# A change to a kernel

A Trainium2 kernel in raw Bass. Each change is traced through the code before it is run; then its result is given, and at the end why.

## The inputs

From the reference program:

~~~python
D_MODEL = 2048
BATCH = 1
SEQ = 256
DEPTH = 1
GRID_W = 64
WIN_H = 8
WIN_W = 16
Q_BLOCK = 128
HEAD_DIM = 128
NA_WIDTH = D_MODEL // 2
NA_HEADS = NA_WIDTH // HEAD_DIM
SSM_WIDTH = D_MODEL // 4
SSM_CH = 16
SSM_GROUPS = SSM_WIDTH // SSM_CH
SSM_STATE = 64
MEM_WIDTH = D_MODEL // 4
MEM_HEADS = 4
MEM_HEAD_DIM = MEM_WIDTH // MEM_HEADS
N_MEM = 256
MIX_WIDTH = NA_WIDTH + SSM_WIDTH + MEM_WIDTH
IN_WIDTH = 3 * NA_WIDTH + SSM_WIDTH + MEM_WIDTH
D_FF = 4 * D_MODEL
EPS = 1e-6
DT_MIN = 1e-3
DT_MAX = 1e-1
LAM_RE_MAX = -1e-4
_first_inputs = first_inputs
_narrow_inputs = first_inputs
HEAD_DIM_2 = 64
GROUP_HEADS = 8
GROUP_WIDTH = GROUP_HEADS * HEAD_DIM_2
N_GROUPS = 4
MIX_WIDTH_2 = N_GROUPS * GROUP_WIDTH
D_FF_2 = 4 * D_MODEL
NEG_INF = -1e30
BIG = 1e9
MLA_Q_RANK = 384
MLA_KV_RANK = 128
MLA_NOPE = 64
MLA_ROPE = 32
MLA_V = HEAD_DIM_2
ROPE_THETA = 10000.0
NSA_KV_HEADS = 2
NSA_KV_WIDTH = NSA_KV_HEADS * HEAD_DIM_2
NSA_CMP_LEN = 32
NSA_CMP_STRIDE = 16
NSA_TOP_N = 8
def setup_inputs(seed=0):
    out = dict(first_inputs(seed))
    for name, value in second_inputs(seed + 1).items():
        if name != "x":
            out[name + "_2"] = value
    return out
def setup_inputs(seed=0):
    import zlib
    import numpy as np
    out = dict(_drawn_inputs(seed))
    spreads = {}
    factors = {'ssm_lam_re': 64.0,
     'b_glu': 3.181,
     'mla_q_norm_2': 8.0,
     'mla_kv_norm_2': 3.906,
     'fox_b_f_2': 23.344,
     'nsa_cmp_pos_2': 3.379,
     'swa_sinks_2': 8.0,
     'ssm_b_re': 3.49,
     'ssm_b_im': 3.377,
     'ssm_c_re': 3.415,
     'ssm_c_im': 3.537}
    for name, (base, spread) in spreads.items():
        noise = np.random.default_rng([zlib.crc32(name.encode()), seed]).standard_normal(out[name].shape)
        drawn = base * np.exp(spread * noise) if base else spread * noise
        out[name] = __import__('jax').numpy.asarray(drawn.astype(out[name].dtype))
    for name, factor in factors.items():
        out[name] = (out[name] * factor).astype(out[name].dtype)
    return out
~~~

## The kernel

This version passes the check below. Parts that the changes do not touch are left out, as marked.

~~~python
import concourse.bass as bass
from concourse import mybir
from contextlib import ExitStack
import numpy as np
S = 256
P = 128
TT = S // P
D = 2048
KT = D // P
DFF = 4 * D
FT = DFF // P
EPS = 1e-6
NEG = -1e30
GRID_W, WIN_H, WIN_W = 64, 8, 16
RPB_W = 2 * WIN_W - 1
RPB_H = 2 * WIN_H - 1
NA_HEADS, NA_D = 8, 128
MEM_HEADS, MEM_D = 4, 128
# ... lines 19 to 24 stand in the diff
NOPE = 64
CMP_LEN, CMP_STRIDE = 32, 16
NCMP = (S - CMP_LEN) // CMP_STRIDE + 1
BUCKETS, MAX_DIST = 32, 128
SWA_WIN = 128
RING = 4
SPLIT = 2
SLOT = 2048
HALF = SLOT // 2
SK = SLOT // 512
# ... lines 35 to 40 left out
NG = sum(w for _, w in GAINS)
# ... lines 42 to 61 left out
def constants():
# ... lines 63 to 65 left out
    c["iota"] = np.tile(np.arange(S, dtype=f), (P, 1))
# ... lines 67 to 94 left out
class Marks:
    def __init__(self, eng, sem, book):
        self.eng, self.sem, self.book, self.n = eng, sem, book, 0
    def did(self, ins, *name):
        ins.then_inc(self.sem, 1)
        self.n += 1
        if name:
            self.book[name] = self.n
    def own(self):
        self.eng.wait_ge(self.sem, self.n)
def program(nc, A, out, seen, book):
# ... lines 106 to 110 left out
    with ctx:
# ... lines 112 to 119 left out
        scratch = place("scratch", 8192, 2 * SPLIT * SLOT)
        xs_t, meml_t = over("x_split", 16384, 2 * KT * S), over("mem_low", 20480, KT * S)
        xn_t, xl_f = place("x_over_high", 16384, KT * S), place("x_over_low", 20480, KT * S)
        xres_t, mix_t = place("residual", 24576, KT * S), place("mixed", 28672, KT * S)
        mixh_t = over("mem_high", 28672, KT * S)
        region = place("region", 32768, 18784)
        ident, ones, gains = place("ident", 51552, P), place("ones", 51680, S), place("gains", 51936, NG)
        rinv, st = place("rinv", 52120, 4 * S), place("small_stats", 53144, 40)
        ps = ctx.enter_context(nc.psum_tensor("ps", [P, 8, 512], f32))
        t5_dram = nc.dram_tensor("t5_table", (2 * HEADS, 2 * S), f32, kind="Internal")
        def tiles(t, a, n, w=S):
            return t[:, a:a + n * w].rearrange("p (t s) -> p t s", s=w)
        xres, xn, mix = tiles(xres_t, 0, KT), tiles(xn_t, 0, KT), tiles(mix_t, 0, KT)
        xs, meml, mixh = tiles(xs_t, 0, KT, 2 * S), tiles(meml_t, 0, KT), tiles(mixh_t, 0, KT)
        xh, xl = xs[:, :, 0:S], xs[:, :, S:2 * S]
        def R(a, n, w=S):
            return tiles(region, a, n, w)
        def gain(name, i=0):
            c = GCOL[name] + i
            return gains[:, c:c + 1]
        q1, k1, v1 = R(0, 8), R(2048, 8), R(4096, 2, 1024)
        qm, km, vm, ut = R(6144, 4), R(7168, 4), R(8192, 2, 512), R(9216, 4)
# ... lines 142 to 155 stand in the diff
        early_sq, near_sq = R(10496, 8), R(12544, 8)
        ssm = [rinv[:, S + 32 * i:S + 32 * i + 32] for i in range(24)]
        xo, hid_f = R(0, KT), region[:, 0:FT * S]
        ytok, sq_out = R(6144, TT, D), R(10240, 4, D // 2)
        diag = rinv[:, S:2 * S].rearrange("p (t q) -> p t q", t=TT)
        ssq, var, phi, epsilon, ssq_a = (st[:, 2 * i:2 * i + 2] for i in range(5))
        LEFT, RIGHT = slice(0, D // 2), slice(D // 2, D)
        spare = R(4096, KT)
        t5 = R(0, 2 * HEADS, 384)
        hot, t5mask, t5tab = (region[:, 17040 + 512 * i:17552 + 512 * i] for i in range(3))
        sq_, sk_ = R(6144, 4), region[:, 7168:7424]
        nq, nk, nv = R(7424, 4), R(8448, 4), R(9472, 2, 384)
        xtok = mix_t.rearrange("p (t f) -> p t f", t=TT)
# ... lines 169 to 200 left out
        pe_done, act_done, dve_done, pool_done = sem("pe_done"), sem("act_done"), sem("dve_done"), sem("pool_done")
# ... lines 202 to 215 left out
        def at(*name):
            return seen[name] if seen is not None else 1
# ... lines 218 to 235 left out
        def wait_piece(eng, product, t, c):
            if c < 3:
                eng.wait_ge(pe_done, at(product, "piece", t, c))
# ... lines 239 to 307 left out
        def branch(n):
            return mix[:, 4 + n % 4]
# ... lines 310 to 315 left out
        def turned_tiles(x):
            c, r = 0, []
            for kt in range(max(1, x["n"] // P)):
                t0 = next(t for t in range(TT) if x["keys"][t] > P * kt)
# ... lines 320 to 325 stand in the diff
            return ps[:, 7, S * (i % 2):S * (i % 2) + S]
        def pair(b):
            return ps[:, 2 * b:2 * b + 2, :]
        def pair4(b):
# ... lines 330 to 351 left out
        def _(sp):
            state = {"n": 0}
            def load(src, cols=SLOT):
                n = state["n"]
                if n >= RING:
                    if n - RING in SPLIT_OF:
                        sp.wait_ge(split_ready, 2 * (SPLIT_OF[n - RING] + 1))
                    else:
                        sp.wait_ge(pe_done, at("slot", n - RING))
# ... lines 361 to 363 left out
                sp.dma_start(dst, src).then_inc(slot_loaded[n % RING], 16)
# ... lines 365 to 370 left out
            def up(name, w):
                for j in range(BODY):
                    load(rows(w, 512 * (j // 4), 512, SK * (j % 4)))
                n0, k0 = SLOT0[name], SPLIT0[name]
                with sp.Fori(1, FF1_ITERS) as i:
                    for j in range(BODY):
                        sp.wait_ge(split_ready, i * (2 * BODY) + 2 * (k0 + j - RING + 1))
                        kt0 = SK * (j % 4)
                        src = w[kt0 * P:(kt0 + SK) * P, bass.ds(i * 1024 + 512 * (j // 4), 512)]
                        sp.dma_start(ring_slot(n0 + j).rearrange("p (k c) -> p k c", k=SK),
                                     src.rearrange("(k p) c -> p k c", p=P)).then_inc(slot_loaded[(n0 + j) % RING], 16)
                state["n"] = n0 + BODY * FF1_ITERS
            def down(name, w, iters):
                for j in range(BODY):
                    load(w[P * j:P * j + P, :])
                n0, k0 = SLOT0[name], SPLIT0[name]
                with sp.Fori(1, iters) as i:
                    for j in range(BODY):
                        sp.wait_ge(split_ready, i * (2 * BODY) + 2 * (k0 + j - RING + 1))
# ... lines 390 to 405 left out
            sp.dma_start(cd, A["ssm_c"]).then_inc(ssm_loaded, 16)
            sp.dma_start(iota, A["iota"]).then_inc(ssm_loaded, 16)
# ... lines 408 to 430 left out
            sp.dma_start(mix_t[:, 1024:1536], A["block2"][:, 544:1056]).then_inc(blk2_loaded, 16)
            sp.dma_start(mix_t[:, 3328:3584], A["cmp_w2"]).then_inc(blk2_loaded, 16)
            sp.dma_start(mix_t[:, 3584:3648], A["cmp_pos"]).then_inc(blk2_loaded, 16)
# ... lines 434 to 452 left out
            for t, c in OUT_ORDER:
# ... lines 454 to 457 left out
                r = slice(P * t, P * t + P)
                sp.dma_start(out[:, 4 * c:4 * c + 4, r], xn[:, 4 * c:4 * c + 4, r]).then_inc(out_written, 16)
            sp.wait_ge(out_written, len(OUT_ORDER) * 16)
        chunk_rounded, chunk_ready = sem("chunk_rounded"), sem("chunk_ready")
# ... lines 462 to 472 stand in the diff
        def _(pe):
            m = Marks(pe, pe_done, book)
            state = {"n": 0}
# ... lines 476 to 484 left out
            def wide(acc, w, x, kts, kt, cols=4):
                for c in range(cols):
                    last = nc.tensor.matmul(acc[:, c], w[:, P * c:P * c + P], x, start=(kt == 0 and c % 2 == 0),
                                            stop=(kt == kts - 1), skip_group_check=True)
# ... lines 489 to 554 left out
            def up(name, norm_name, product, scaled_by=None, between=None):
                k0, a0 = SPLIT0[name], ACC0[name]
                def body(i, first=False):
                    if first:
                        first_columns(product, scaled_by)
                    for j in range(BODY):
# ... lines 561 to 565 left out
                        for q in range(SK):
# ... lines 567 to 582 left out
                            for c in range(4):
                                o, w = hidden_ps(g)[:, c], slice(P * c, P * c + P)
                                nc.tensor.matmul(o, wh[:, q, w], xs[:, kt], start=(kt == 0), stop=False, skip_group_check=True)
                                last = nc.tensor.matmul(o[:, 0:S], wl[:, q, w], xh[:, kt], start=False, stop=(kt == KT - 1),
                                                        skip_group_check=True)
# ... lines 588 to 595 left out
            def down(name, iters, norm_name=None):
                k0, a0 = SPLIT0[name], ACC0[name]
# ... lines 598 to 676 left out
            def norm(name, sq, groups, bank=4):
                for g, parts_ in enumerate(groups):
                    for i, (t, ready) in enumerate(parts_):
                        pe.wait_ge(*ready)
# ... lines 681 to 712 stand in the diff
                if i == 0:
                    pe.wait_ge(dve_done, at("yev", CHUNKS - 1))
                if i >= 2:
                    pe.wait_ge(dve_done, at("scaled", i - 2))
# ... lines 717 to 719 left out
            def turn1(i):
# ... lines 721 to 723 left out
                for kt, t0, c0 in turned_tiles(x):
                    for t in range(t0, TT):
                        c = c0 + P * (t - t0)
                        last = nc.tensor.transpose(turned_ps(i)[:, c:c + P], p[:, S * t + P * kt:S * t + P * kt + P], ident[:, :])
                m.did(last, "turned", i)
            def value1(i):
# ... lines 730 to 733 left out
                if i == MEM_HEADS:
                    pe.wait_ge(act_done, at("evac", "v0"))
# ... lines 736 to 822 left out
            def duo_scores(p):
                x = duos[p]
                n = x["n"]
                for t, _, w in KEYS2:
# ... lines 827 to 830 left out
                    if x["extra"]:
                        rows = [slice(64 * a, 64 * a + 8) for a in range(2)]
                        col = [ident[64 * a:64 * a + 8, 64 * a + h:64 * a + h + 1] for a, h in enumerate(x["heads"])]
# ... lines 834 to 836 left out
            def duo_turn(p):
# ... lines 838 to 840 left out
                for a in range(2):
                    for kt, t, c in turns_of(x):
                        k0 = (KEYS2[t][1] if n == S else n * t) + P * kt
                        last = nc.tensor.transpose(ps[0:w, 6 + a, c:c + P], prob2[:, p % 2, a, k0:k0 + w], ident[:, :])
                m.did(last, "turned2", p)
            def duo_value(p):
                x = duos[p]
                w = min(P, x["n"])
                turns = turns_of(x)
# ... lines 850 to 855 left out
            def duo_step(p):
# ... lines 857 to 866 left out
                for first, group_name in ((FOX0 + 3, "fva"), (FOX0 + 5, "fvb")):
                    if p == first:
                        pe.wait_ge(act_done, at("evac", group_name))
# ... lines 870 to 875 left out
                if p == SWA0:
                    pe.wait_ge(act_done, at("evac", "sq"))
# ... lines 878 to 886 left out
                if j == 1:
                    folded_sums("x", x_sq, 5)
            group3("memv", "mem", mixh, meml, "tall", after=x_sums)
# ... lines 890 to 905 stand in the diff
                    ssm_y(Y_AFTER[k])
                if k in UNITS_AFTER:
                    attend1(UNITS_AFTER[k])
# ... lines 909 to 915 left out
            for g in ("q0", "k0", "qm", "q1", "k1"):
# ... lines 917 to 922 left out
            def dense(name, form="wide", width=512, sk=SK, after=None):
                b = DENSE2.index(name)
                if b >= 2:
                    pe.wait_ge(act_done, at("evac", DENSE2[b - 2]))
# ... lines 927 to 959 left out
            def queries_turned(b):
                name = ("uqa", "uqb")[b]
                pe.wait_ge(act_done, at("evac", name))
# ... lines 963 to 966 left out
            def keys(b):
                pe.wait_ge(act_done, at("evac", ("uqar", "uqbr")[b]))
# ... lines 969 to 972 left out
            def latent(kt):
# ... lines 974 to 987 left out
                if kt == 12:
                    pe.wait_ge(act_done, at("evac", "kna"))
                    m.did(tall(pair(3), raw("ukv")[:, 512:1024], mix[:, 3], 1, 0), "slot", SLOT0["ukv"])
                    book["acc", "mv"] = m.n
                if kt == 14:
                    pe.wait_ge(dve_done, at("small_scaled"))
                    pe.wait_ge(act_done, at("evac", "knb"))
# ... lines 995 to 998 left out
            def compress(b, part):
                name = ("cmpk", "cmpv")[b]
                if part == 0:
                    pe.wait_ge(dve_done, at("kcp", b))
                    pe.wait_ge(act_done, at(*(("gates",) if b else ("evac", "mv"))))
# ... lines 1004 to 1031 left out
            pe.wait_ge(act_done, at("evac", "cmpv2"))
            for g in WOVEN:
                def duos_after(kt, g=g):
                    sk = KT // len(WOVEN[g])
                    j, q = kt // sk, kt % sk
                    ticks = TICKS[g, j]
# ... lines 1038 to 1041 left out
                    if g == "fva" and kt == 8:
                        pe.wait_ge(act_done, at("evac", "fk"))
# ... lines 1044 to 1084 left out
        def _(act):
# ... lines 1086 to 1112 left out
            def row_copy(name, product, t, c, squared):
                wait_piece(act, product, t, c)
                src = piece_ps(product, t, c)
# ... lines 1116 to 1145 left out
            def round_slot(name, j, i=0, cols=SLOT):
# ... lines 1147 to 1150 left out
                for h in range(2):
                    r = slice(cols // 2 * h, cols // 2 * (h + 1))
                    nc.scalar.activation(split_slot(wh_t, k)[:, r], ring_slot(n)[:, r], ACT.Copy).then_inc(rounded, 1)
            def round_part(name, j, h):
# ... lines 1155 to 1162 left out
                nc.scalar.activation(split_slot(wh_t, k)[:, r], ring_slot(n)[:, r], ACT.Copy).then_inc(rounded, 1)
# ... lines 1164 to 1167 left out
            def acc_done(name):
# ... lines 1169 to 1171 left out
                else:
                    act.wait_ge(pe_done, at("acc", name))
            def evac(name, dst, src=None, bias=None):
                acc_done(name)
                src = acc4(name) if src is None else src
                nc.scalar.activation(dst, src, ACT.Copy).then_inc(acc_freed, 1)
                act.wait_ge(acc_freed, ACC0[name] + (2 if name == "v1" else 1))
                m.own()
                m.did(nc.scalar.activation(st[:, 36:37], onec, ACT.Copy), "evac", name)
            def evac_hidden(name, g, i=0):
                act.wait_ge(split_used, i * BODY + (SPLIT0[name] + 4 * (g + 1)))
                act.wait_ge(gains_loaded, 16)
                nc.scalar.activation(cut(hid_f, i, 1024 * g, 2048, 1024).rearrange("p (c s) -> p c s", s=S), hidden_ps(g)[:, :, S:2 * S],
                                     ACT.Copy).then_inc(hidden_low, 1)
# ... lines 1186 to 1188 left out
            def t5_read(chunks):
                act.wait_ge(chunk_ready, chunks)
                act.wait_ge(t5_out, 16)
                src = bass.AP(t5_dram.ap().tensor, 1, [[1, P], [2 * S, 2 * HEADS], [1, 384]])
                act.dma_start(t5, src).then_inc(t5_loaded, 16)
            def residual_row(t):
                act.wait_ge(pe_done, at("residual_turned", t))
                for half, side in enumerate((LEFT, RIGHT)):
                    src = ps[:, 4 + 2 * half:6 + 2 * half, :].rearrange("p b c -> p (b c)")
# ... lines 1198 to 1203 left out
            def final_out(t, c):
                act.wait_ge(pe_done, at("final", "turned", t, c))
# ... lines 1206 to 1223 left out
            def chunk(name, q, i=0):
# ... lines 1225 to 1231 left out
                nc.scalar.activation(xh[:, 4 * (q % 2):4 * (q % 2) + 4],
                                     cut(hid_f, i, 1024 * q, 2048, 1024).rearrange("p (t s) -> p t s", s=S), ACT.Copy).then_inc(chunk_rounded, 1)
# ... lines 1234 to 1259 left out
            def turned1(i):
                act.wait_ge(pe_done, at("turned", i))
                if i >= 2:
                    act.wait_ge(pe_done, at("value", i - 2))
                m.did(nc.scalar.activation(units[i]["probTs"][:, i % 2, :], turned_ps(i), ACT.Copy), "probT", i)
            def outs1(i):
                act.wait_ge(pe_done, at("value", i))
# ... lines 1267 to 1274 left out
            def round_half(name, j, h):
                n, k = SLOT0[name] + j, SPLIT0[name] + j
                if h == 0:
                    act.wait_ge(slot_loaded[n % RING], 16 * (n // RING + 1))
                    act.wait_ge(split_used, k - SPLIT + 1)
                r = slice(HALF * h, HALF * (h + 1))
                nc.scalar.activation(split_slot(wh_t, k)[:, r], ring_slot(n)[:, r], ACT.Copy).then_inc(rounded, 1)
            def duo_back(p):
                if 0 <= p - 2 < ND:
                    x = duos[p - 2]
                    act.wait_ge(pe_done, at("turned2", p - 2))
                    w, c = min(P, x["n"]), P * len(turns_of(x))
                    m.did(nc.scalar.activation(probT2[0:w, :, 0:c], ps[0:w, 6:8, 0:c], ACT.Copy), "probT2", p - 2)
                if 0 <= p - 3 < ND:
                    d = p - 3
                    kind, n = duos[d]["outs"]
                    act.wait_ge(pe_done, at("value2", d))
# ... lines 1292 to 1318 left out
            act.dma_start(ident[:, :], A["ident"]).then_inc(ident_loaded, 16)
# ... lines 1320 to 1342 left out
            dt, mag, s1, c1 = ssm[3], ssm[4], ssm[5], ssm[6]
# ... lines 1344 to 1352 left out
            for t in range(TT):
                last = nc.scalar.activation(vm[:, t], accs("memv")[:, t], ACT.Copy, scale=var[:, t:t + 1])
# ... lines 1355 to 1359 left out
            m.did(nc.scalar.activation(st[:, 36:37], onec, ACT.Copy), "evac", "memv")
            def tables(i):
                act.wait_ge(pool_done, at("turns", i))
# ... lines 1363 to 1366 left out
                m.did(nc.scalar.activation(sinb[i % 2], turns, ACT.Sin, scale=6.283185))
                m.did(nc.scalar.activation(cosb[i % 2], turns, ACT.Abs), "turned_in", i)
                m.own()
# ... lines 1370 to 1376 stand in the diff
                rpb = A["na_rpb"]
                for r in range(S // GRID_W):
                    for rk in range(S // GRID_W):
# ... lines 1380 to 1411 stand in the diff
            evac("v0", v1[:, :, 0:512], accs("v0"))
            attend1(3)
            attend1(4)
            act.wait_ge(pe_done, at("acc", "glu"))
# ... lines 1416 to 1424 left out
            m.did(nc.scalar.activation(st[:, 36:37], onec, ACT.Copy), "glu_gate")
            attend1(5)
            act.wait_ge(dve_done, at("ssm_out"))
            square("ssmn", mix[:, 8:12], early_sq)
# ... lines 1429 to 1435 left out
            act.wait_ge(pe_done, at("slot", SLOT0["v1b"]))
# ... lines 1437 to 1521 left out
            act.wait_ge(pe_done, at("gates_turned"))
# ... lines 1523 to 1526 left out
            for b, name in enumerate(("cmpk", "cmpv")):
                act.wait_ge(pe_done, at("acc", name))
                if b:
                    act.wait_ge(pe_done, at("acc", "cmpk2"))
                m.did(nc.scalar.activation(ch[0:64, 0], pair(3 - b)[0:64, 0, 0:NCMP], ACT.Copy))
                m.did(nc.scalar.activation(ch[64:128, 0], pair(3 - b)[64:128, 1, 0:NCMP], ACT.Copy), "evac", name)
# ... lines 1533 to 1540 left out
            evac2("nq", nq, pair4(0))
            homes = {"sq": (sq_, pair4(1)), "fq": (fq, pair4(0)), "fk": (fk, pair4(1)),
                     "fva": (fv[:, :, 0:256], pair(0)[:, :, 0:256]), "fvb": (fv[:, :, 256:512], pair(1)[:, :, 0:256])}
            act.wait_ge(dve_done, at("ready2"))
# ... lines 1545 to 1558 stand in the diff
                    duo_exps(p)
                    if p == SWA0 + 3:
                        square("latent", mix[:, 0:4], xo[:, 0:4])
                    if p == FOX0:
                        root("latent", 1)
                    if p == FOX0 + 1:
                        act.wait_ge(dve_done, at("branches", 3))
                        m.did(nc.scalar.activation(xo[:, 4:8], mix[:, 8:12], ACT.Square), "window", "sq", 0)
                    if p == FOX0 + 2:
                        m.own()
                        m.did(nc.scalar.activation(xo[:, 8:12], mix[:, 12:16], ACT.Square), "window", "sq", 1)
# ... lines 1570 to 1600 left out
        @block.gpsimd
        def _(pool):
            m = Marks(pool, pool_done, book)
            MAGIC = 12582912.0
# ... lines 1605 to 1613 stand in the diff
                m.own()
                m.did(nc.gpsimd.tensor_scalar(tmpb, tmpb, MAGIC, MAGIC, ALU.add, ALU.subtract))
                m.did(nc.gpsimd.tensor_tensor(turns, time, col(10), ALU.mult))
                m.own()
                m.did(nc.gpsimd.tensor_tensor(turns, turns, tmpb, ALU.subtract))
                m.own()
                m.did(nc.gpsimd.tensor_tensor(tmpb, time, col(11), ALU.mult))
                m.own()
                m.did(nc.gpsimd.tensor_tensor(turns, turns, tmpb, ALU.add))
                m.own()
                m.did(nc.gpsimd.tensor_scalar(turns, turns, 0.5, -0.5, ALU.min, ALU.max), "turns", i)
# ... lines 1625 to 1643 left out
        def _(dve):
            m = Marks(dve, dve_done, book)
            V = nc.vector
            def tt(o, a, b, op, *name):
                m.did(V.tensor_tensor(o, a, b, op), *name)
# ... lines 1649 to 1659 left out
            def token_factor(name):
                dve.wait_ge(pe_done, at(name, "sum"))
# ... lines 1662 to 1721 left out
            def final_out(t, c):
                dve.wait_ge(pe_done, at("final", "turned", t, c))
                g = gains[:, GCOL["final"] + 4 * c:GCOL["final"] + 4 * c + 4].unsqueeze(2).to_broadcast([P, 4, P])
                m.did(V.tensor_tensor(xn[:, 4 * c:4 * c + 4, P * t:P * t + P], turned_bank(t, c), g, ALU.mult), "final", "out", t, c)
            def residual_gained(name, col, then=None, bank=0):
                for kt in range(KT):
                    dve.wait_ge(pe_done, at(name, "column", kt | 1))
# ... lines 1729 to 1733 left out
            def residual(name, then=None):
                for kt in range(0, KT, 2):
                    dve.wait_ge(pe_done, at(name, "column", kt + 1))
                    r = slice(kt, kt + 2)
                    src = ps[:, kt // 2 % 4, :].rearrange("p (t s) -> p t s", s=S)
# ... lines 1739 to 1746 left out
            def moments(name, dims, bank=4):
                dve.wait_ge(pe_done, at(name, "sum"))
# ... lines 1749 to 1756 left out
            def moment(name, row, d, got):
                dve.wait_ge(pe_done, at(name, "sum"))
# ... lines 1759 to 1783 left out
            def slot_half(name, j, h, i=0, cols=SLOT):
# ... lines 1785 to 1787 left out
                V.tensor_tensor(split_slot(wl_t, k)[:, r], ring_slot(n)[:, r], split_slot(wh_t, k)[:, r].bitcast(f32),
                                ALU.subtract).then_inc(split_ready, 1)
# ... lines 1790 to 1807 left out
            def t5_mask():
                dve.wait_ge(t5_in, 48)
                dve.wait_ge(pe_done, at("t5_table"))
# ... lines 1811 to 1844 left out
            def down(name, pending):
                def chunk(q, i=0):
                    r = slice(4 * (q % 2), 4 * (q % 2) + 4)
                    dve.wait_ge(chunk_rounded, i * 2 + (CHUNK0[name] + q + 1))
                    V.tensor_tensor(xl[:, r], cut(hid_f, i, 1024 * q, 2048, 1024).rearrange("p (t s) -> p t s", s=S), xh[:, r].bitcast(f32),
                                    ALU.subtract).then_inc(chunk_ready, 1)
# ... lines 1851 to 1872 left out
            def scale1(i):
                x = units[i]
                r = i % 4
                dve.wait_ge(pe_done, at("scores", i))
                if i >= 3:
                    dve.wait_ge(pe_done, at("turned", i - 3))
# ... lines 1879 to 1905 left out
            def low_half(name, j, h):
# ... lines 1907 to 1909 left out
                V.tensor_tensor(split_slot(wl_t, k)[:, r], ring_slot(n)[:, r], split_slot(wh_t, k)[:, r].bitcast(f32),
                                ALU.subtract).then_inc(split_ready, 1)
            def duo_scale(p, negsink):
                x, r = duos[p], p % 2
                n = x["n"]
                dve.wait_ge(pe_done, at("scores2", p))
# ... lines 1916 to 1996 left out
            dve.wait_ge(pe_done, at("mem", "sum"))
# ... lines 1998 to 2007 left out
            V.tensor_tensor(km, acc4("memk"), rinv[:, 0:S].unsqueeze(1).to_broadcast([P, 4, S]), ALU.mult).then_inc(acc_freed, 1)
# ... lines 2009 to 2016 left out
            lr, li, dt, mag, s1, c1 = ssm[0], ssm[1], ssm[3], ssm[4], ssm[5], ssm[6]
            lrdt, f, af, fhi, flo, th, nn, a1, a2, a3, wr, wi = ssm[7:19]
            MAGIC = 12582912.0
            ts = lambda o, a, x, y, p, q=None: m.did(V.tensor_scalar(o, a, x, y, p, q) if q is not None else V.tensor_scalar(o, a, x, None, p))
# ... lines 2021 to 2025 left out
            ts(nn, th, float(np.float32(1 / (2 * np.pi))), MAGIC, ALU.mult, ALU.add)
            m.own()
            ts(nn, nn, MAGIC, None, ALU.subtract)
# ... lines 2029 to 2035 left out
            ts(f, th, float(np.float32(1 / (2 * np.pi))), None, ALU.mult)
            m.own()
            ts(f, f, 0.5, -0.5, ALU.min, ALU.max)
            m.own()
            m.did(V.scalar_tensor_tensor(af, f, -1.0, f, ALU.mult, ALU.max))
            ts(fhi, f, 192.0, 192.0, ALU.add, ALU.subtract)
# ... lines 2042 to 2051 stand in the diff
            tt(nn, nn, th, ALU.add)
            m.own()
            m.did(V.reciprocal(nn, nn))
            tt(wr, a1, lr, ALU.mult)
            tt(th, a2, li, ALU.mult)
            tt(wi, a2, lr, ALU.mult)
            tt(a3, a1, li, ALU.mult)
            m.own()
            tt(wr, wr, th, ALU.add)
            tt(wi, wi, a3, ALU.subtract)
            m.own()
            tt(wr, wr, nn, ALU.mult)
            tt(wi, wi, nn, ALU.mult)
# ... lines 2065 to 2071 stand in the diff
            tt(x2, bre, wide32(wi), ALU.mult)
            m.own()
# ... lines 2074 to 2089 stand in the diff
                else:
                    tt(o, yp[:, ::-1], o, ALU.add, "yev", i)
            flat = lambda a: a.rearrange("p t s -> p (t s)")
            decays(0)
# ... lines 2094 to 2105 stand in the diff
                tt(gr, ta, tb, ALU.add)
                m.own()
                tt(ta, bui, cs, ALU.mult)
                tt(tb, bur, sn, ALU.mult, "read", i)
                m.own()
                tt(gi, ta, tb, ALU.subtract)
                m.own()
                if i:
                    dve.wait_ge(act_done, at("decay", i))
                for g in (gr, gi):
                    m.did(V.tensor_tensor_scan(flat(g), decay_f, flat(g), 0.0, ALU.mult, ALU.add), "scanned", i)
                if i:
                    yev(i - 1)
                m.own()
                tt(ta, cs, gr, ALU.mult)
                m.did(V.scalar_tensor_tensor(tb, sn, -1.0, gi, ALU.mult, ALU.mult))
# ... lines 2122 to 2127 stand in the diff
            tt(ga, y, y, ALU.mult)
            m.own()
            ts(ga, ga, 0.044715, 1.0, ALU.mult, ALU.add)
            m.own()
# ... lines 2132 to 2136 left out
            ts(ga, ga, 0.5, None, ALU.mult)
            book["gelu",] = m.n
            ts(gc[:, :, 0:1], gains[:, GCOL["b_glu"]:GCOL["b_glu"] + 4].unsqueeze(2), 0.5, None, ALU.mult)
            book["half_b",] = m.n
# ... lines 2141 to 2188 left out
            dve.wait_ge(pe_done, at("attn2", "sum"))
# ... lines 2190 to 2196 left out
            dve.wait_ge(act_done, at("evac", "mla_c"))
            tt(mix[:, 0:4], mix[:, 0:4], by_keys(4), ALU.mult, "mla_scaled")
            ts(by_query, by_token, HD ** -0.5, None, ALU.mult)
            dve.wait_ge(act_done, at("evac", "small"))
# ... lines 2201 to 2222 left out
            dve.wait_ge(act_done, at("evac", "nk"))
            tt(nk, nk, by_keys(4), ALU.mult)
            m.own()
            for b in range(2):
                src = nk[:, b]
# ... lines 2228 to 2232 left out
            for b, name in enumerate(("uqar", "uqbr")):
                dve.wait_ge(act_done, at("evac", name))
# ... lines 2235 to 2243 left out
            dve.wait_ge(act_done, at("evac", "small"))
            r32 = slice(64, 96)
            tmp = kper
            dve.wait_ge(act_done, at("evac", "kper"))
# ... lines 2248 to 2254 left out
            for b, name in enumerate(("cmpk", "cmpv")):
                dve.wait_ge(act_done, at("evac", name))
# ... lines 2257 to 2276 left out
            for (g, j), (nxt, q) in zip(WOVEN_SLOTS, AHEAD):
                ticks = TICKS[g, j]
                for slot, name, x in ((("sq", 1), "nq", nq), (("fk", 1), "fq", fq), (("fva", 0), "fk", fk)):
                    if (g, j) == slot:
                        dve.wait_ge(act_done, at("evac", name))
# ... lines 2282 to 2326 left out
def pack(inputs):
# ... lines 2328 to 2343 left out
    bd, cd = np.zeros((2, 2, 16, 2, ST, 2, CH), f), np.zeros((2, 2, 16, 2, ST, 2, CH), f)
    for i, part in enumerate(("re", "im")):
# ... lines 2346 to 2393 left out
~~~

## The check

Each version is built for the chip and then run in the instruction-level simulator with its race detector on. The run must end, and the outputs must be finite and agree with the reference within bounds. A version can fail by a data race, a semaphore race, a deadlock, NaN or inf, wrong values, a read of memory that it has not written, or a refusal by the build. The simulator fills memory that was never written with NaN and refuses most reads of bytes that still belong to an earlier tile. The race detector takes semaphore waits and drains, with what follows from them, as order. Queue order serves between TensorE's matmuls and transposes, except in the row-tile case below; on another engine it does not order a compute instruction's write after an earlier compute instruction's read, whatever the distance. It also counts as data races, when nothing orders them, two engines on one PSUM bank and 32-partition quadrant, reads included; two matmuls from different row tiles of one tiling mode into one bank and quadrant; and two Pool instructions in which different Q7 cores both read or both write the same 16 partitions, the cores being counted from each operand's start partition. A wait on an engine's compute instruction covers its earlier compute instructions. Most reads of SBUF or PSUM bytes last written under another tensor's name are refused, padding included.

## Change 1, to the kernel above

~~~diff
--- before.py
+++ after.py
@@ -19,6 +19,7 @@
 GROUPS, CH, ST = 32, 16, 64
 SSM_W = 512
 CHUNKS = 8
+HT = S // 2
 LAM_MAX = -1e-4
 HEADS, HD = 8, 64
 ROPE = 32
@@ -142,14 +143,15 @@
         mem_sq, mem_f, x_sq = R(0, KT), R(4096, KT), R(14592, KT)
         iota = region[:, 10240:10496]
         bbarT, cd, bd = R(10496, 16, P), R(12544, 64, 32), R(8192, 64, 32)
-        bt = [R(1024 * i, 32, 32) for i in range(4)]
-        cosb = [R(14592, 4), R(15616, 4)]
-        sinb = [R(16640, 4), R(17664, 4)]
-        gre, gim, t2b, tmpb = (tiles(scratch, 1024 * i, 4) for i in range(4))
+        bt = [R(1024 * i, 32, 32) for i in range(6)]
+        cosb = [R(14592, 4, HT), R(15104, 4, HT)]
+        sinb = [R(15616, 4, HT), R(16128, 4, HT)]
+        bbarE, cdE = tiles(scratch, 4096, 16, P), tiles(scratch, 6144, 64, 32)
         ga, gb, gc = R(17152, 4), R(10496, 4), region[:, 11520:11524].unsqueeze(2)
-        decay, t1b, turns = mix[:, 0:4], mix[:, 4:8], mix[:, 12:16]
-        decay_f = mix_t[:, 0:1024]
-        rotated = [(t1b, t2b, gre, gim), tuple(tiles(scratch, 4096 + 1024 * i, 4) for i in range(4))]
+        decay, tmpb, turns = tiles(mix_t, 0, 4, HT), tiles(mix_t, 1024, 4, HT), tiles(mix_t, 3072, 4, HT)
+        decay_f = mix_t[:, 0:4 * HT]
+        same_step = mix_t[:, 2048 - 256:2048].rearrange("p (i c) -> p i c", c=32)
+        rotated = [tuple(tiles(scratch, 2048 * b + 512 * i, 4, HT) for i in range(4)) for b in range(2)]
         na_bias = tiles(xl_f, 0, 8, 512)
         na_mask = v1[:, 0, 512:1024]
         prob1, probT1 = R(14592, 3, 512), R(16128, 2, 512)
@@ -320,6 +322,8 @@
                 r.append((kt, t0, c))
                 c += S - P * t0
             return r
+        def y_ps(i):
+            return ps[:, 5 + i % 2, S:2 * S]
         def turned_ps(i):
             return ps[:, 6, :]
         def out_ps(i):
@@ -462,11 +466,10 @@
         CHUNK0 = {"ff2_1": 0, "ff2_2": FT // 4}
         HIDDEN0 = {"ff1_1": 0, "ff1_2": FT // 4}
         GAINS_OF = {"mlp": "mlp_pre"}
-        PERIOD = 11
-        Y_AFTER = {18 + PERIOD * i: i for i in range(CHUNKS - 1)}
-        Y_AFTER[89] = CHUNKS - 1
-        BU_AFTER = {21 + PERIOD * i: i + 2 for i in range(CHUNKS - 2)}
-        BU_AFTER[0], BU_AFTER[8] = 0, 1
+        PERIOD = 5
+        TURN_AFTER = 0
+        BU_AFTER = {3 + PERIOD * i: i for i in range(CHUNKS)}
+        Y_AFTER = {8 + PERIOD * i: i for i in range(CHUNKS)}
         UNITS_AFTER = {90 + 2 * i: i for i in range(11)}
         GLU_AFTER, SSM_SUM_AFTER, MEM_SUM_AFTER = 99, 105, 109
         @block.tensor
@@ -681,32 +684,54 @@
                         last = nc.tensor.matmul(ps[:, bank + g // 2, S * (g % 2):S * (g % 2) + S], ones[:, 0:P], sq[:, t],
                                                 start=(i == 0), stop=(i == len(parts_) - 1))
                 m.did(last, name, "sum")
+            def turn_inputs(which):
+                for part, src in enumerate(bt[2:4] if which == 0 else bt[4:6]):
+                    src = src.rearrange("p t s -> p (t s)")
+                    for k in range(8):
+                        o = 8 * part + k
+                        last = nc.tensor.transpose(ps[:, 4 + o // 4, P * (o % 4):P * (o % 4) + P], src[:, P * k:P * k + P], ident[:, :])
+                m.did(last, "bbar_turned", which)
+            def step_products():
+                for i in range(CHUNKS):
+                    for q in range(2):
+                        for j in range(4):
+                            k = 4 * i + j
+                            last = nc.tensor.matmul(ps[32 * j:32 * j + 32, 4, 256 + 32 * i:288 + 32 * i], bt[2 + q][:, k], cd[:, 32 * q + k],
+                                                    start=(q == 0), stop=(q == 1), skip_group_check=True)
+                m.did(last, "same_step")
+            def by_step(i, odd):
+                x = ut[:, i % 4] if i < 4 else ut[:, i % 4, ::-1]
+                return x[:, odd::2]
             def bu(i):
                 if i == 0:
-                    pe.wait_ge(act_done, at("bbarT"))
+                    pe.wait_ge(act_done, at("bbarT", 1))
                     pe.wait_ge(act_done, at("evac", "u"))
-                if i == 1:
-                    pe.wait_ge(dve_done, at("read", 0))
-                if i >= 2:
-                    pe.wait_ge(dve_done, at("yev", i - 2))
-                d, jt = i // 4, i % 4
-                x = ut[:, jt] if d == 0 else ut[:, jt, ::-1]
+                else:
+                    pe.wait_ge(dve_done, at("read", i - 1))
                 for part in range(2):
-                    for j in range(4):
-                        r = slice(32 * j, 32 * j + 32)
-                        last = nc.tensor.matmul(ps[:, 4 + j, S * part:S * part + S], bbarT[r, 8 * part + i, :], x[r],
-                                                start=True, stop=True, tile_position=(32 * j, 0))
+                    for odd, w in enumerate((bbarE, bbarT)):
+                        for j in range(4):
+                            r = slice(32 * j, 32 * j + 32)
+                            last = nc.tensor.matmul(ps[:, 4 + j, HT * part:HT * part + HT], w[r, 8 * part + i, :], by_step(i, odd)[r],
+                                                    start=(odd == 0), stop=(odd == 1), tile_position=(32 * j, 0), skip_group_check=True)
                 m.did(last, "bu", i)
             def ssm_y(i):
                 pe.wait_ge(dve_done, at("h", i))
-                if i + 1 < CHUNKS:
-                    pe.wait_ge(dve_done, at("read", i + 1))
-                else:
-                    pe.wait_ge(dve_done, at("yev", i - 1))
-                for q, (c, x) in enumerate(zip((0, 0, 32, 32), rotated[i % 2])):
-                    for j in range(4):
-                        last = nc.tensor.matmul(ps[32 * j:32 * j + 32, 4, 0:S], cd[:, c + 4 * i + j], x[:, j], start=(q == 0),
-                                                stop=(q == 3), skip_group_check=True)
+                if i == 0:
+                    pe.wait_ge(act_done, at("same_step"))
+                    pe.wait_ge(dve_done, at("cd_stepped"))
+                if i >= 2:
+                    pe.wait_ge(dve_done, at("yev", i - 2))
+                for j in range(4):
+                    r = slice(32 * j, 32 * j + 32)
+                    nc.tensor.matmul(y_ps(i)[r, 0::2], same_step[r, i], by_step(i, 0)[r], start=True, stop=False,
+                                     tile_position=(32 * j, 32 * j), skip_group_check=True)
+                for w, t0, n in ((cdE, 2, HT - 1), (cd, 1, HT)):
+                    for q, (c, x) in enumerate(zip((0, 0, 32, 32), rotated[i % 2])):
+                        for j in range(4):
+                            r = slice(32 * j, 32 * j + 32)
+                            last = nc.tensor.matmul(y_ps(i)[r, t0::2], w[:, c + 4 * i + j], x[:, j, 0:n], start=False,
+                                                    stop=(q == 3), skip_group_check=True)
                 m.did(last, "y", i)
             def score1(i):
                 x = units[i]
@@ -890,16 +915,18 @@
             group("u", xn, ready="x")
             pe.wait_ge(dve_done, at("bbar"))
             pe.wait_ge(dve_done, at("x", "sumread"))
-            for part, src in enumerate((bt[2], bt[3])):
-                src = src.rearrange("p t s -> p (t s)")
-                for k in range(8):
-                    o = 8 * part + k
-                    last = nc.tensor.transpose(ps[:, 4 + o // 4, P * (o % 4):P * (o % 4) + P], src[:, P * k:P * k + P], ident[:, :])
-            m.did(last, "bbar_turned")
+            turn_inputs(0)
             state["k"] = 0
             def steps():
                 k = state["k"]
                 state["k"] += 1
+                if k == TURN_AFTER:
+                    pe.wait_ge(act_done, at("bbarT", 0))
+                    pe.wait_ge(dve_done, at("bbar_stepped"))
+                    turn_inputs(1)
+                if k == TURN_AFTER + 1:
+                    pe.wait_ge(act_done, at("bbarT", 1))
+                    step_products()
                 if k in BU_AFTER:
                     bu(BU_AFTER[k])
                 if k in Y_AFTER:
@@ -1370,7 +1397,7 @@
                 m.did(nc.scalar.activation(cosb[i % 2], cosb[i % 2], ACT.Sin, scale=-6.283185, bias=halfpi), "tables", i)
             def decays(i):
                 act.wait_ge(dve_done, at("scanned", i - 1))
-                m.did(nc.scalar.activation(decay[:, :, 1:S], ssm[4][:, 4 * i:4 * i + 4].unsqueeze(2).to_broadcast([P, 4, S - 1]),
+                m.did(nc.scalar.activation(decay[:, :, 1:HT], ssm[19][:, 4 * i:4 * i + 4].unsqueeze(2).to_broadcast([P, 4, HT - 1]),
                                            ACT.Copy), "decay", i)
             def na_loads():
                 act.dma_start(na_mask, A["na_mask"]).then_inc(na_loaded, 16)
@@ -1380,32 +1407,38 @@
                         src = bass.AP(rpb.tensor, (rk - r + WIN_H - 1) * RPB_W + WIN_W - 1, [[NA_HEADS * RPB_H * RPB_W - 1, GRID_W], [RPB_H * RPB_W, NA_HEADS], [1, GRID_W]])
                         c0 = S * (r // 2) + GRID_W * rk
                         act.dma_start(na_bias[64 * (r % 2):64 * (r % 2) + 64, :, c0:c0 + GRID_W], src).then_inc(na_loaded, 16)
+            def inputs_turned(which):
+                act.wait_ge(pe_done, at("bbar_turned", which))
+                m.did(nc.scalar.activation((bbarE if which else bbarT).rearrange("p a s -> p (a s)"),
+                                           ps[:, 4:8, :].rearrange("p b c -> p (b c)"), ACT.Copy), "bbarT", which)
+            evac("u", ut)
+            inputs_turned(0)
             tables(0)
-            evac("u", ut)
-            act.wait_ge(pe_done, at("bbar_turned"))
-            m.did(nc.scalar.activation(bbarT.rearrange("p a s -> p (a s)"), ps[:, 4:8, :].rearrange("p b c -> p (b c)"), ACT.Copy), "bbarT")
+            inputs_turned(1)
+            act.wait_ge(pe_done, at("same_step"))
+            m.did(nc.scalar.activation(same_step.rearrange("p i c -> p (i c)"), ps[:, 4, 256:512], ACT.Copy), "same_step")
             tables(1)
             decays(1)
             tables(2)
-            evac("q0", q1[:, 0:4])
             decays(2)
             tables(3)
-            evac("k0", k1[:, 0:4])
-            na_loads()
+            evac("q0", q1[:, 0:4])
             decays(3)
             tables(4)
             decays(4)
             tables(5)
-            evac("qm", qm)
             decays(5)
             tables(6)
-            evac("q1", q1[:, 4:8])
+            evac("k0", k1[:, 0:4])
             decays(6)
             tables(7)
+            na_loads()
             decays(7)
-            evac("k1", k1[:, 4:8])
             act.wait_ge(dve_done, at("gelu_in"))
             m.did(nc.scalar.activation(gb, gb, ACT.Tanh, scale=0.7978845608028654), "gelu_tanh")
+            evac("qm", qm)
+            evac("q1", q1[:, 4:8])
+            evac("k1", k1[:, 4:8])
             attend1(0)
             attend1(1)
             attend1(2)
@@ -1545,14 +1578,14 @@
             for (g, j), (nxt, q) in zip(WOVEN_SLOTS, AHEAD):
                 ticks = TICKS[g, j]
                 for c, p in enumerate(ticks):
-                    if len(ticks) == 1:
-                        for h in (0, 1):
-                            round_half(nxt, q, h)
                     if c == 0 and j == 0 and g in DONE_BY:
                         done = DONE_BY[g]
                         if done == "fq":
                             act.wait_ge(pe_done, at("scores2", NSA0 - 1))
                         (evac_rows if done == "fva" else evac2)(done, *homes[done])
+                    if len(ticks) == 1:
+                        for h in (0, 1):
+                            round_half(nxt, q, h)
                     duo_back(p)
                     if len(ticks) == 2:
                         round_half(nxt, q, c)
@@ -1605,9 +1638,9 @@
             pool.wait_ge(dve_done, at("frac"))
             pool.wait_ge(ssm_loaded, 64)
             pool.wait_ge(split_used, SPLIT0["memv"] + 4)
-            time = iota.unsqueeze(1).to_broadcast([P, 4, S])
+            time = iota[:, 0:S:2].unsqueeze(1).to_broadcast([P, 4, HT])
             for i in range(CHUNKS):
-                col = lambda k: ssm[k][:, 4 * i:4 * i + 4].unsqueeze(2).to_broadcast([P, 4, S])
+                col = lambda k: ssm[k][:, 4 * i:4 * i + 4].unsqueeze(2).to_broadcast([P, 4, HT])
                 if i:
                     pool.wait_ge(act_done, at("turned_in", i - 1))
                 m.did(nc.gpsimd.tensor_tensor(tmpb, time, col(8), ALU.mult))
@@ -2042,10 +2075,12 @@
             m.own()
             tt(flo, f, fhi, ALU.subtract, "frac")
             dve.wait_ge(act_done, at("sc1"))
-            tt(a1, mag, c1, ALU.mult)
+            mag2, step_re, step_im = ssm[19], ssm[20], a2
+            tt(step_re, mag, c1, ALU.mult)
             tt(a2, mag, s1, ALU.mult)
-            m.own()
-            ts(a1, a1, -1.0, None, ALU.add)
+            tt(mag2, mag, mag, ALU.mult)
+            m.own()
+            ts(a1, step_re, -1.0, None, ALU.add)
             tt(nn, lr, lr, ALU.mult)
             tt(th, li, li, ALU.mult)
             m.own()
@@ -2065,7 +2100,7 @@
             m.own()
             wide32 = lambda a: a.unsqueeze(2).to_broadcast([P, 32, 32])
             bre, bim = bd[:, 0:32], bd[:, 32:64]
-            x1, x2, br, bi = bt
+            x1, x2, br, bi, er, ei = bt
             tt(br, bre, wide32(wr), ALU.mult)
             tt(x1, bim, wide32(wi), ALU.mult)
             tt(bi, bim, wide32(wr), ALU.mult)
@@ -2074,16 +2109,25 @@
             tt(br, br, x1, ALU.subtract)
             tt(bi, bi, x2, ALU.add, "bbar")
             ts(cd[:, 32:64], cd[:, 32:64], -1.0, None, ALU.mult)
+            def stepped(out, a, b, sign):
+                tt(x1, a, wide32(step_re), ALU.mult)
+                tt(x2, b, wide32(step_im), ALU.mult)
+                m.own()
+                tt(out, x1, x2, ALU.add if sign > 0 else ALU.subtract, "bbar_stepped")
+                m.own()
+            m.own()
+            stepped(er, br, bi, -1)
+            stepped(ei, bi, br, 1)
             dve.wait_ge(split_used, SPLIT0["memv"] + 4)
             def decays(i):
-                m.did(V.tensor_copy(decay, mag[:, 4 * i:4 * i + 4].unsqueeze(2).to_broadcast([P, 4, S])))
+                m.did(V.tensor_copy(decay, mag2[:, 4 * i:4 * i + 4].unsqueeze(2).to_broadcast([P, 4, HT])))
                 m.own()
                 m.did(V.memset(decay[:, :, 0:1], 0.0))
             def yev(i):
                 d, jt = i // 4, i % 4
                 dve.wait_ge(pe_done, at("y", i))
                 m.own()
-                yp = ps[:, 4, 0:S]
+                yp = y_ps(i)
                 o = mix[:, 8 + jt]
                 if d == 0:
                     m.did(V.scalar_tensor_tensor(o, ut[:, jt], gain("ssm_d", jt), yp, ALU.mult, ALU.add), "yev", i)
@@ -2094,12 +2138,10 @@
             for i in range(CHUNKS):
                 cs, sn = cosb[i % 2], sinb[i % 2]
                 ta, tb, gr, gi = rotated[i % 2]
-                bur, bui = ps[:, 4:8, 0:S], ps[:, 4:8, S:2 * S]
+                bur, bui = ps[:, 4:8, 0:HT], ps[:, 4:8, HT:2 * HT]
                 dve.wait_ge(pe_done, at("bu", i))
                 m.own()
                 dve.wait_ge(act_done, at("tables", i))
-                if i == 0:
-                    dve.wait_ge(act_done, at("bbarT"))
                 tt(ta, bur, cs, ALU.mult)
                 tt(tb, bui, sn, ALU.mult)
                 m.own()
@@ -2122,6 +2164,10 @@
                 m.own()
                 tt(gr, sn, gr, ALU.mult)
                 tt(gi, cs, gi, ALU.mult, "h", i)
+                if i == 0:
+                    stepped(cdE[:, 0:32], cd[:, 0:32], cd[:, 32:64], 1)
+                    stepped(cdE[:, 32:64], cd[:, 32:64], cd[:, 0:32], -1)
+                    book["cd_stepped",] = m.n
             yev(CHUNKS - 1)
             y = mix[:, 8:12]
             m.own()
~~~

### Trace

1. The hunks in order.
- `HT = S // 2` gives 128.
- `bt` grows from 4 to 6 tiles (region 0 to 6144). `cosb` and `sinb` move to region 14592 to 16640 at half width. `bbarE` and `cdE` sit in scratch 4096 to 8192. `decay`, `tmpb` and `turns` are halved. `same_step` is mix_t 1792 to 2048. `rotated` uses scratch 0 to 4096.
- `y_ps(i)` is bank 5 + i % 2, columns 256 to 512.
- The schedule becomes `PERIOD = 5`: bu(i) at step 3 + 5i, y(i) at step 8 + 5i.
- PE: `turn_inputs`, `step_products` (bank 4, columns 256 to 512), a two-term `bu`, and a new `ssm_y`, with changed waits.
- ACT: half-width decays, `inputs_turned`, the `same_step` copy, evacuations moved; in the woven loop `round_half` moves after the evacuation.
- Pool: time is `iota[:, 0:S:2]`.
- DVE: `mag2`, `step_re`, `step_im`, `stepped`, half-width reads, `cd_stepped`.

2. Layout. Each rotated tile is 4 × 128 = 512 wide. Set 0 takes 0 to 2048 and set 1 takes 2048 to 4096, so `bbarE` at 4096 to 6144 and `cdE` at 6144 to 8192 are clear of both. In mix_t, decay is 0 to 512, tmpb 1024 to 1536, same_step 1792 to 2048, and turns 3072 to 3584. `yev` writes mix 8 to 11, which is 2048 to 3072. None of these overlap. cosb ends at 15616, where sinb begins.

3. Algebra. Is the two-step recurrence right? The new bu adds bbarE times the even inputs to bbarT times the odd inputs, so the scan over pairs gives the state at odd times with decay mag². Odd outputs use cd from column 1 with n = 128. Even outputs from 2 use cdE with n = 127, plus same_step on all evens. At t = 0 only same_step contributes, which is right from a zero state. step_re and step_im are mag·c1 and mag·s1. `step_im` is a2, and the printed lines after it only read a2. The signs in cdE follow from `cd[:, 32:64]` already being negated: c_re·re + (−c_im)·im, and (−c_im)·re − c_re·im. Both are right.

4. Accumulation bits in y. The first writes are the same_step matmuls with `start=True` on even columns of quadrant j. The PSUM page of the Trainium skill says such a flag clears the whole bank on the written quadrants. The odd columns then meet clear bits and overwrite, and the even ones accumulate. The four row tiles go to four different quadrants, so no two row tiles share a bank and quadrant here. In bu, row tile j owns bank 4 + j alone. In part 1, the start clears bits of part 0, whose group has already ended. This is correct.

5. Setup order. `turn_inputs(1)` waits for `bbarT, 0`, so ACT has finished reading banks 4 to 7, and for `bbar_stepped`, which covers er, ei and the negated cd. `step_products` at k = 1 waits for `bbarT, 1` and then writes bank 4. ACT waits for `same_step` on pe_done, then runs the copy reading `ps[:, 4, 256:512]`.
Who holds PE back during that read? At k = 3, bu(0) waits for `at("bbarT", 1)` and `at("evac", "u")`. Both precede the same_step copy on ACT. bu(0), j = 0, then writes `ps[:, 4, 0:256]` across all partitions. The columns differ but the bank and quadrants are the same. `pe.wait_ge(act_done, at("same_step"))` stands only in `ssm_y(0)` at k = 8. The printed waits leave the ACT read and bu(0) unordered. Between k = 1 and k = 3 are the q0 group's matmuls, whose lines are omitted. Rounding on ACT queued after the copy might order it indirectly, so this place is probable rather than closed.

6. The steady loop. Trip k = 8: `steps` runs bu(1) first, waiting for `read, 0`, then ssm_y(0), waiting for `h, 0`, same_step and cd_stepped. DVE after `h, 0` does the stepped products, then for i = 1 waits for `bu, 1` and the tables. It then reads `ps[:, 4:8, 0:HT]` and the other half, which covers banks 4 to 7. ssm_y(0) writes bank 5, columns 256 to 512. What orders those? PE waits for nothing past cd_stepped. DVE waits for bu(1), issued before y(0). DVE's wait on `y, 0` comes only in `yev(0)`, after the scan of i = 1, behind these reads. The removed line `pe.wait_ge(dve_done, at("read", i + 1))` was the one that put y(i) after the reads. Disjoint columns do not help, since a bank collision goes by bank and quadrant. This is unordered from printed lines, for both engines.

7. Middle trip, i = 3. bu(4) at k = 23 waits for `read, 3` and writes banks 4 to 7. DVE, after `read, 3` and the scan, runs `yev(2)`, which reads y_ps(2) in bank 5, columns 256 to 512. The old wait on `yev, i-2` in bu is gone, and y(i)'s own `yev, i-2` comes after bu in the step. So bu(4) can write bank 5 during yev(2)'s read. At the last pair, y(7) at k = 43 waits for h(7), with no bu after it, so only the last trip is free of the first form.

8. Could some hidden wait close step 6? Both functions are printed whole, and `steps` runs bu then ssm_y with nothing between them. On DVE, from `h, 0` to the reads of bu(1), the only printed waits on other engines are on `bu, 1` and the tables. The tables for chunk 1 are issued before decays(1) and do not depend on y(0). No path remains.

9. Hang check. The qm group begins at k = 32. If it waits for q0's evacuation, that follows decays(2) and tables(3), which need bu up to 1 and y(0); all are issued by k = 8. k0's evacuation follows tables(6), which needs h(4), hence bu(4) and y(3), both at k = 23, before q1 at 48. qm's evacuation needs y(7) at k = 43, before k1 at 64. No cycle shows. The exact accumulator waits are left out.

10. Remaining places. Pool keeps one output per instruction with waits between; `turned_in` still guards turns. The woven swap moves a rounding behind an evacuation and adds no access. The `decay` write by ACT waits for `scanned`.

11. Weighing. The arithmetic and the layout hold. The fault met on every schedule is the missing order between PE's y(i) or bu(i+1) writes and DVE's reads in banks 5 and 6, with the bank 4 copy against bu(0) likely before it. The forecast is a PSUM bank conflict reported as a data race.

Verdict before the run: it fails with a data race (chance of passing: 5 in 100).

### Result

The version deadlocked.

~~~text
DeadlockException: Deadlock detected!
simulate(): machine quiescent with 54 timeline(s) still parked — deadlock:
  core 0 I-10188: parked on SemWait { wait: SyncWait { sync_type: semaphore, id: 100, ant_name: Some("pe_done"), wait_mode: sem_ge_imm, wait_value: Some(11), wait_reg: None }, receive_overhead_ns: 11 }
  core 0 I-108: parked on SemWait { wait: SyncWait { sync_type: semaphore, id: 100, ant_name: Some("pe_done"), wait_mode: sem_ge_imm, wait_value: Some(10), wait_reg: None }, receive_overhead_ns: 0 }
  core 0 I-1151: parked on SemWait { wait: SyncWait { sync_type: semaphore, id: 102, ant_name: Some("dve_done"), wait_mode: sem_ge_imm, wait_value: Some(107), wait_reg: None }, receive_overhead_ns: 29 }
~~~

## Trying a fix

The message, cut to three of 54 waits, parks one on `dve_done` 107 and two on `pe_done`, 11 and 10. `Marks.did` keeps one count per name, so the last writer wins. `stepped`, added by the change, books "bbar_stepped" four times, the last after `h, 0`. PE waits for that count at k = 0, before `bu(0)`, while DVE needs `bu, 0`: a cycle. The wait for 107 is likely this one. A repair must book the name after `ei`. The same slip: PE and ACT both book "same_step", so ACT's wait on `pe_done` takes ACT's count; PE's mark needs its own name. Behind the deadlock stand the races of steps 5 to 7: `bu(0)` needs ACT's copy, `bu(i)` needs `yev, i-2`, and `ssm_y(i)` needs `read, i+1`.

~~~diff
--- before.py
+++ after.py
@@ -699,5 +699,5 @@
                             last = nc.tensor.matmul(ps[32 * j:32 * j + 32, 4, 256 + 32 * i:288 + 32 * i], bt[2 + q][:, k], cd[:, 32 * q + k],
                                                     start=(q == 0), stop=(q == 1), skip_group_check=True)
-                m.did(last, "same_step")
+                m.did(last, "step_products")
             def by_step(i, odd):
                 x = ut[:, i % 4] if i < 4 else ut[:, i % 4, ::-1]
@@ -705,8 +705,10 @@
             def bu(i):
                 if i == 0:
-                    pe.wait_ge(act_done, at("bbarT", 1))
+                    pe.wait_ge(act_done, at("same_step"))
                     pe.wait_ge(act_done, at("evac", "u"))
                 else:
                     pe.wait_ge(dve_done, at("read", i - 1))
+                if i >= 2:
+                    pe.wait_ge(dve_done, at("yev", i - 2))
                 for part in range(2):
                     for odd, w in enumerate((bbarE, bbarT)):
@@ -721,6 +723,6 @@
                     pe.wait_ge(act_done, at("same_step"))
                     pe.wait_ge(dve_done, at("cd_stepped"))
-                if i >= 2:
-                    pe.wait_ge(dve_done, at("yev", i - 2))
+                if i + 1 < CHUNKS:
+                    pe.wait_ge(dve_done, at("read", i + 1))
                 for j in range(4):
                     r = slice(32 * j, 32 * j + 32)
@@ -1416,5 +1418,5 @@
             tables(0)
             inputs_turned(1)
-            act.wait_ge(pe_done, at("same_step"))
+            act.wait_ge(pe_done, at("step_products"))
             m.did(nc.scalar.activation(same_step.rearrange("p i c -> p (i c)"), ps[:, 4, 256:512], ACT.Copy), "same_step")
             tables(1)
@@ -2114,9 +2116,10 @@
                 tt(x2, b, wide32(step_im), ALU.mult)
                 m.own()
-                tt(out, x1, x2, ALU.add if sign > 0 else ALU.subtract, "bbar_stepped")
+                tt(out, x1, x2, ALU.add if sign > 0 else ALU.subtract)
                 m.own()
             m.own()
             stepped(er, br, bi, -1)
             stepped(ei, bi, br, 1)
+            book["bbar_stepped",] = m.n
             dve.wait_ge(split_used, SPLIT0["memv"] + 4)
             def decays(i):
~~~

Each mark now names one event that precedes its waiter, so setup can reach `bu(0)`. The added waits close no cycle: `read, i+1` needs `bu(i+1)`, issued just before `ssm_y(i)`, and `yev, i-2` needs `y(i-2)`, issued one period before `bu(i)`. They put accesses to banks 4 to 7 in order. The dropped wait in `ssm_y` is covered by `h, i`, which follows `yev, i-1` on DVE. The remaining risk is an overlap with a left-out access, or wrong values; a pass is likelier than not. Chance of passing: 77 in 100.

The patched version passed the check.

The run confirms that the booking and name edits, taken together, remove the deadlock; the patched version was not run on a chip. It does not prove the three added waits for the races, since no run tested them or the "same_step" rename alone. The patch cures the fault and keeps the change. The overlap of `ssm_y(i)` with DVE's reads of `bu(i+1)` that it removes was the race of step 6. The `same_step` wait left in `ssm_y(0)` is now redundant.

## Why change 1 failed

The rule comes from the code: `did` executes `self.book[name] = self.n`, and `at` returns that last count. Before the change PE's setup waited on `"bbar"`, which the printed lines record once, ahead of any wait for `bu`. A chip would hang as well, since the wait cannot be satisfied; the Trainium skill's page on debugging hangs lists this as a cause.

The trace in hindsight. Step 5 went wrong. It took `bbar_stepped` as a mark that "covers er, ei and the negated cd" without asking which call recorded it last. The calls under `if i == 0:`, beside `self.book[name] = self.n`, gave the answer. Step 9 looked for cycles only in the later evacuations and never at k = 0. Step 11 called a race the fault met on every schedule, though the stop comes before `bu(0)`.

Step 5 also missed that PE and ACT both record `"same_step"`.

The races of steps 6 and 7 follow from the printed waits; that of step 5 does so only if no omitted line orders the copy before `bu(0)`. No run shows any of them. The patched version orders all three places.

To carry over. When a change puts a recorded mark inside a helper, or reuses its name on another engine, list every call that records it and take the last count as the value awaited. Then check that the producer can reach that count without work queued behind the wait.
